# A change to a kernel

A Trainium2 kernel in raw Bass. Each change is traced through the code before it is run; then its result is given, and at the end why.

## The inputs

From the reference program:

~~~python
D_MODEL = 1024
BATCH = 1
SEQ = 256
DEPTH = 1
MEM_LEN = 256
GLA_HEADS = 4
GLA_DK = 64
GLA_DV = 128
GLA_RANK = 16
GLA_TAU = 16.0
GLA_CHUNK = 64
GLA_QK = GLA_HEADS * GLA_DK
GLA_V = GLA_HEADS * GLA_DV
FOX_HEADS = 4
FOX_HD = 128
FOX_W = FOX_HEADS * FOX_HD
FOX_BLOCK = 128
MEM_HEADS = 4
MEM_HD = 128
MEM_W = MEM_HEADS * MEM_HD
N_BRANCH = 3
BRANCH_W = 512
D_FF = -(-8 * D_MODEL // (3 * 256)) * 256
EPS = 1e-6
IN_SIZES = (GLA_QK, GLA_QK, GLA_V, GLA_V, GLA_RANK,
            FOX_W, FOX_W, FOX_W, FOX_HEADS,
            MEM_W,
            N_BRANCH * D_MODEL)
IN_WIDTH = sum(IN_SIZES)
IN_OFFSETS = tuple(int(o) for o in np.cumsum(IN_SIZES)[:-1])
DEPTH_2 = 2
N_MIXERS = 2
NORM_EPS = 1e-6
NEG = -1e30
D_FF_2 = 4 * D_MODEL
RET_HEADS = 4
RET_DK = D_MODEL // RET_HEADS
RET_DV = 2 * RET_DK
RET_CHUNK = 128
RET_THETA = 10000.0
RET_IN = 2 * RET_HEADS * RET_DK + 2 * RET_HEADS * RET_DV
MOBA_HEADS = 8
MOBA_DH = D_MODEL // MOBA_HEADS
MOBA_BLOCK = 256
def setup_inputs(seed=0):
    out = dict(first_inputs(seed))
    for name, value in second_inputs(seed + 1).items():
        if name != "x":
            out[name + "_2"] = value
    return out
def setup_inputs(seed=0):
    import zlib
    import numpy as np
    out = dict(_drawn_inputs(seed))
    spreads = {}
    factors = {'g_gla_out': 35.448,
     'b_fox_f': 26.056,
     'g_fox_q': 104.588,
     'g_fox_k': 107.333,
     'g_mem': 8.0,
     'g_mem_q': 8.0,
     'g_mem_k': 8.0,
     'ln_mlp_post_1_2': 21.488,
     'b_gla_a': 3.072,
     'g_ffn': 8.0,
     'ln_mix_post_0_2': 42.184,
     'ln_mlp_pre_0_2': 37.408,
     'ln_mlp_post_0_2': 40.816,
     'ln_mix_pre_1_2': 3.489,
     'ln_mix_post_1_2': 44.016,
     'ln_mix_pre_0_2': 4.31,
     'ln_mlp_pre_1_2': 8.0}
    for name, (base, spread) in spreads.items():
        noise = np.random.default_rng([zlib.crc32(name.encode()), seed]).standard_normal(out[name].shape)
        drawn = base * np.exp(spread * noise) if base else spread * noise
        out[name] = __import__('jax').numpy.asarray(drawn.astype(out[name].dtype))
    for name, factor in factors.items():
        out[name] = (out[name] * factor).astype(out[name].dtype)
    return out
~~~

## The kernel

This version passes the check below. Parts that the changes do not touch are left out, as marked.

~~~python
from contextlib import ExitStack
import numpy as np
import concourse.bass as bass
from concourse import mybir
F32 = mybir.dt.float32
F32R = mybir.dt.float32r
U32 = mybir.dt.uint32
EXP_AND_LN = 6
ALU = mybir.AluOpType
ACT = mybir.ActivationFunctionType
AX = mybir.AxisListType
P = 128
TOK = 256
D = 1024
DK = D // P
C = 512
# ... lines 17 to 22 left out
HD = 128
RING = 4
GK = 4
# ... lines 26 to 28 left out
def plan():
    G, U, kts = {}, {}, []
# ... lines 31 to 63 left out
    return G, U, kts
G, U, KTS = plan()
NG = len(KTS)
UNITS = list(U)
GEND = {n: (G[UNITS[k + 1]] if k + 1 < len(UNITS) else NG) for k, n in enumerate(UNITS)}
def plan_drain():
    drain, count = {}, {"act": 0, "dve": 0}
    for n in UNITS:
        by = "dve" if n.startswith(("gate", "branch", "wout", "ffd", "reto", "down", "mobao")) else "act"
        drain[n] = (by, count[by])
        count[by] += 2
# ... lines 75 to 83 left out
IN_COLS = {"gqk": 0, "gv": 512, "gg": 1024, "fq": 1552, "fk": 2064, "fv": 2576, "mq": 3092}
GATE_COL = {"gla": 3604, "fox": 3604 + D, "mem": 3604 + 2 * D}
BRANCH_ROW = {"gla": 0, "fox": 1, "mem": 2}
def plan_aux():
    plan, used = {}, [0] * 4
    def use(name, banks, first=0):
# ... lines 90 to 96 stand in the diff
    use("gaT", [1])
    use("z", [0])
    use("mkT", [2, 3])
    use("foxcum", [1])
    use("cum", [2])
    use("suf", [3])
# ... lines 103 to 150 left out
AUX = plan_aux()
# ... lines 152 to 171 left out
    at = 0
# ... lines 173 to 199 left out
CPACK = pack_constants()
GAIN_COLS = {}
# ... lines 202 to 206 left out
NGAIN = _at
# ... lines 208 to 221 left out
def build(nc, wstream, x_in, mem_in, cpack, gpack, wsmall, w_a2, b_a, b_fox, b_gate, post, rett, mobat, dmask, out):
    ctx = ExitStack()
    with ctx:
        KB = 1024
        BASE = 16640
        def at(name, shape, kb, dt=F32):
            return nc.alloc_sbuf_tensor_at(name, shape, dt, offset=BASE + int(kb * KB))
        raw = at("raw", [P, RING, GK, C], 0)
        Wh = at("Wh", [P, RING, GK, C], 32, F32R)
        Wl = at("Wl", [P, RING, GK, C], 64, F32R)
# ... lines 232 to 234 left out
        cst = at("cst", [P, CPACK.shape[1]], 120)
        gains = at("gains", [P, NGAIN], 124.25)
        sc = at("sc", [P, NSCAL], 124.5)
        grow = at("grow", [P, D], 127)
        R = 131
        memTh = at("memTh", [P, DK, TOK], R, F32R)
        memTl = at("memTl", [P, DK, TOK], R + 8, F32R)
# ... lines 242 to 275 left out
        mrows = at("mrows", [P, 2, D], R + 52)
# ... lines 277 to 281 left out
        RQ = at("RQ", [P, 2, D], R)
        RK = at("RK", [P, 2, D], R + 8)
# ... lines 284 to 287 left out
        RV = at("RV", [P, 4, 2, C], R + 32)
        ryTl = at("ryTl", [P, 16, TOK], R + 32, F32R)
        RG = at("RG", [P, 4, 2, C], R + 48)
        rtab = at("rtab", [P, 2, 2, 256], R + 64)
        rscT = at("rscT", [P, 4, 384], R + 64)
        rdm = at("rdm", [P, 4, 384], R + 70)
        rtmp = at("rtmp", [P, 2, C], 127)
        rge = at("rge", [P, 2, C], 127)
        hTh = at("hTh", [P, MLPK, TOK], R, F32R)
        hTl = at("hTl", [P, MLPK, TOK], R + 32, F32R)
# ... lines 298 to 304 stand in the diff
        BK = at("BK", [P, 2, 2, C], R + 8)
        byTh = at("byTh", [P, 8, TOK], R, F32R)
        byTl = at("byTl", [P, 8, TOK], R + 8, F32R)
        BV = at("BV", [P, 2, 2, C], R + 16)
        bqT = at("bqT", [P, 8, TOK], R + 24)
        bkT = at("bkT", [P, 8, TOK], R + 32)
        bprob = at("bprob", [P, 4, 2, TOK], R + 40)
# ... lines 312 to 315 left out
        ps = [ctx.enter_context(nc.psum_tensor(f"ps{i}", [P, C], F32)) for i in range(4)]
        aux = [ctx.enter_context(nc.psum_tensor(f"aux{i}", [P, C], F32)) for i in range(4)]
        def K(name, a=0, b=None):
            o, w = CONST[name]
            return cst[:, o + a:o + (w if b is None else b)]
        def gcol(name, k=0):
            o, _ = GAIN_COLS[name]
            return gains[:, o + k:o + k + 1]
        def S(name, a=0, b=None):
# ... lines 325 to 328 left out
        def sem(name):
            if name not in sems:
                sems[name] = ctx.enter_context(nc.semaphore(name))
            return sems[name]
        landed = [sem(f"landed{i}") for i in range(RING)]
        hi_ready = sem("hi_ready")
        lo_ready = sem("lo_ready")
        gran_used = sem("gran_used")
        half_done = sem("half_done")
        drained = {"act": sem("drained_act"), "dve": sem("drained_dve")}
        aux_ready = [sem(f"aux_ready{i}") for i in range(4)]
        aux_free = [sem(f"aux_free{i}") for i in range(4)]
        x_rows = x_in.rearrange("(t p) d -> p t d", p=P)
# ... lines 342 to 347 stand in the diff
            else:
                eng.wait_ge(gran_used, GEND[name])
        def wait_drained(eng, name, t):
            eng.wait_ge(drained[DRAIN[name][0]], reads(name, t))
        def ss_count(p, n, t):
            return 2 * t + n + 1 if p == "p4" else 2 * n + t + 1
        def bank(name, t):
            return ps[2 * (U[name] % 2) + t][:, :]
        def wait_aux(eng, name, b=0):
            k, n = AUX[(name, b)]
            eng.wait_ge(aux_ready[k], n)
            return aux[k]
        def wait_read(eng, name, b=0):
            k, n = AUX[(name, b)]
            eng.wait_ge(aux_free[k], n)
        def free(ins, name, b=0):
# ... lines 364 to 380 stand in the diff
                    sp.wait_ge(lo_ready, i * RING + (j + 1 - RING))
                    sp.dma_start(raw[:, j, :, :], by_ring[i, j]).then_inc(landed[j], 16)
            for g in range(NG // RING * RING, NG):
                sp.wait_ge(lo_ready, g + 1 - RING)
                sp.dma_start(raw[:, g % RING, :, :], wstream[g]).then_inc(landed[g % RING], 16)
            for t in range(2):
                for n in range(2):
                    sp.wait_ge(sem("x6_rows"), 2 * t + n + 1)
                    sp.dma_start(out_rows[:, t, n * C:(n + 1) * C], x[:, t, n * C:(n + 1) * C]).then_inc(sem("out_done"), 16)
            sp.wait_ge(sem("out_done"), 64)
        @block.gpsimd
        def _(pool):
# ... lines 393 to 398 left out
            def times_head(rows, key):
                pool.wait_ge(sem("norm_rstd"), NORMS[key])
                v = per_head(rows)
                return nc.gpsimd.tensor_tensor(v, v, S(f"{key}_rstd").unsqueeze(2).broadcast_to([P, 8, HD]), ALU.mult)
            def head_norm(key, unit, rows, before):
# ... lines 404 to 406 left out
                nc.gpsimd.tensor_tensor(sq[:, :, :], rows[:, :, :], rows[:, :, :], ALU.mult).then_inc(sem(f"{key}_sq"), 1)
                power(key, 8)
                times_head(rows, key).then_inc(sem(f"{key}_unit"), 1)
            pool.wait_ge(sem("mem_in1"), 16)
# ... lines 411 to 422 left out
            for e in range(3):
                nc.gpsimd.tensor_tensor(gla_e[:, 1 + e, :, :], gla_e[:, 1 + e, :, :],
                                        GQK[:, :, 0:256] if e == 0 else GQK[:, :, 256:512],
                                        ALU.mult).then_inc(sem("gla_in"), 1)
            pool.wait_ge(sem("gg_rec"), 1)
            wait_drained(pool, "gg", 1)
            nc.gpsimd.tensor_tensor(GG[:, :, :], GG[:, :, :], gexp[:, :, :], ALU.mult).then_inc(sem("gg_silu"), 1)
# ... lines 430 to 432 left out
            nc.gpsimd.tensor_tensor(sq[:, :, :], go[:, :, :], go[:, :, :], ALU.mult).then_inc(sem("go_sq"), 1)
            power("go", 8)
            pool.wait_ge(sem("gg_silu"), 1)
            nc.gpsimd.tensor_tensor(GG[:, :, :], go[:, :, :], GG[:, :, :], ALU.mult).then_inc(sem("go_gated"), 1)
# ... lines 437 to 450 left out
            def swiglu(n, count):
                pool.wait_ge(sem("lsig_ready"), count + 2)
                gup = gu[:, n % 2, :, 0:256]
                nc.gpsimd.tensor_tensor(gup, gup, gu[:, n % 2, :, 256:512], ALU.mult).then_inc(sem("ff_prod"), 1)
                pool.wait_ge(sem("ff_prod"), count + 1)
                pool.wait_ge(sem("ff_rec"), count + 1)
                nc.gpsimd.tensor_tensor(gup, gup, fe[:, n % 2, :, :], ALU.mult).then_inc(sem("ff_h"), 1)
# ... lines 458 to 462 left out
            pool.wait_ge(gran_used, G["ret0"])
            pool.dma_start(rtab[:, :, :, :], rett).then_inc(sem("rtab_in"), 16)
            pool.dma_start(rdm[:, :, :], dmask).then_inc(sem("rdm_in"), 16)
            for h in range(4):
                wait_drained(pool, f"ret{8 + h}", 1)
                pool.wait_ge(sem("rg_rec"), h + 1)
                nc.gpsimd.tensor_tensor(RG[:, h, :, :], RG[:, h, :, :], rge[:, :, :], ALU.mult).then_inc(sem("rg_silu"), 1)
# ... lines 470 to 472 left out
            pool.dma_start(grow[:, :], post[0:1, :].broadcast_to([P, D])).then_inc(sem("post_in"), 16)
            def after_mix(p, xk, nxt):
# ... lines 475 to 478 left out
                if nxt is not None:
                    pool.wait_ge(drained["dve"], nxt[1])
                    pool.dma_start(grow[:, :], post[nxt[0]:nxt[0] + 1, :].broadcast_to([P, D])).then_inc(sem("post_in"), 16)
# ... lines 482 to 498 left out
            def rope(k, unit, rows, key):
# ... lines 500 to 503 left out
                for m, (half, f) in enumerate(((0, cos), (1, sin), (1, cos), (0, sin))):
                    nc.gpsimd.tensor_tensor(btmp[:, m, :, :, :], halves[half], f, ALU.mult).then_inc(sem("rope_part"), 1)
                pool.wait_ge(sem("rope_part"), 4 * k + 4)
                nc.gpsimd.tensor_tensor(halves[0], btmp[:, 0, :, :, :], btmp[:, 1, :, :, :], ALU.subtract).then_inc(sem("rope_half"), 1)
# ... lines 508 to 517 left out
        def _(pe):
            def half_granule(slot, th, tl, kts, pair, t, first, last, ready=None):
                for j, kt in enumerate(kts):
                    if ready:
                        ready(kt)
                    for q, (a, w) in enumerate(((th, Wh), (th, Wl), (tl, Wh))):
                        mm = nc.tensor.matmul(ps[2 * pair + t][:, :], a[:, kt, t * P:(t + 1) * P], w[:, slot, j, :],
# ... lines 525 to 527 left out
            def granule(slot, lo_value, th, tl, kts, pair, first, last, read_out):
                pe.wait_ge(lo_ready, lo_value)
                for t in range(2):
                    if first:
                        read_out(t)
                    mm = half_granule(slot, th, tl, kts, pair, t, first, last)
                    if t == 0 and last:
                        mm.then_inc(half_done, 1)
                mm.then_inc(gran_used, 1)
# ... lines 537 to 551 left out
            def tile_by_tile(steps, before, steps0=None, ready=None):
                assert len(steps) <= RING
                for t in range(2):
                    for k, (name, g, (th, tl)) in enumerate(steps0 if steps0 and t == 0 else steps):
                        if (t, k) in before:
                            before[(t, k)]()
                        if t == 0:
                            pe.wait_ge(lo_ready, g + 1)
                        if g == G[name]:
                            bank_read(name)(t)
                        mm = half_granule(g % RING, th, tl, kts_of(name, g), U[name] % 2, t, g == G[name], g == GEND[name] - 1,
                                          ready if t == 0 and name == steps[0][0] else None)
                        if t == 1:
                            mm.then_inc(gran_used, 1)
                        elif g == GEND[name] - 1:
                            mm.then_inc(half_done, 1)
# ... lines 568 to 570 left out
            def open_aux(name, b=0):
                k, n = AUX[(name, b)]
                if n > 1:
                    pe.wait_ge(aux_free[k], n - 1)
                return aux[k]
            def done(ins, name, b=0):
                ins.then_inc(aux_ready[AUX[(name, b)][0]], 1)
            def turn(name, b, blocks):
                o = open_aux(name, b)
                for at, src in blocks:
                    tr = nc.tensor.transpose(o[0:src.shape[1], at:at + P], src, ident)
                done(tr, name, b)
            def turn_rows(name, rows, b):
                turn(name, b, [(kk * TOK + t * P, rows[:, t, (2 * b + kk) * P:(2 * b + kk + 1) * P])
                               for kk in range(2) for t in range(2)])
            def turn_tile(name, rows, ready, t):
                for b in range(2):
                    ready(t, b)
                    turn(name, 2 * t + b, [(j * P, rows[:, t, (4 * b + j) * P:(4 * b + j + 1) * P]) for j in range(4)])
# ... lines 590 to 592 left out
                return lambda: wait_operand(name, (b,))
            def begin(names, name, rows, ready):
                tile_by_tile(steps_of(names, (xTh, xTl)),
                             {(0, 0): half_ready(name, 0), (0, 1): half_ready(name, 1), (0, 2): next_tile(name, rows, ready, 1),
                              (1, 0): half_ready(name, 2), (1, 1): half_ready(name, 3)})
            def wait_operand(name, banks):
                for b in banks:
# ... lines 600 to 634 stand in the diff
            def narrow():
                pe.wait_ge(sem("cst_in"), 16)
                wait_operand("xT", range(4))
                pe.wait_ge(sem("wsm_lo"), 1)
                o = open_aux("small")
                for k in range(DK):
                    nc.tensor.matmul(o[0:20, :], wsmh[:, k, :], xT[:, :, k, :], start=(k == 0), stop=False, skip_group_check=True)
                    mm = nc.tensor.matmul(o[0:20, 0:TOK], wsml[:, k, :], xTh[:, k, :], start=False, stop=(k == DK - 1),
                                          skip_group_check=True)
                done(mm, "small")
            product("mv", (memTh, memTl), before={0: turn_x, 1: narrow})
            wait_read(pe, "small")
            o = open_aux("rows20")
            for t in range(2):
                at0 = slice(t * P, (t + 1) * P)
                nc.tensor.matmul(o[:, 32 * t:32 * t + 20], narT[:, 0, at0], ident[0:20, 0:20], start=True, stop=False)
                mm = nc.tensor.matmul(o[:, 32 * t:32 * t + 20], narT[:, 1, at0], ident[0:20, 0:20], start=False, stop=True)
            done(mm, "rows20")
            def turn_ga():
                pe.wait_ge(sem("ga_rows"), 2)
                turn("gaT", 0, [(t * P, S("ga", 17 * t, 17 * t + 17)) for t in range(2)])
# ... lines 656 to 659 left out
            for t in range(2):
                mm = nc.tensor.matmul(o[:, t * 256:(t + 1) * 256], gaT[:, t * P:(t + 1) * P], wa2[:, :], start=True, stop=True)
            done(mm, "z")
            def turn_mk_and_sums():
                pe.wait_ge(sem("mk_unit"), 1)
                for b in range(2):
                    turn_rows("mkT", MK, b)
# ... lines 667 to 669 left out
                mm = nc.tensor.matmul(o[:, 4:8], K("ones"), S("lf", 0, 4), start=False, stop=True, skip_group_check=True)
# ... lines 671 to 673 left out
            for name, mat in (("cum", "chunk_upto"), ("suf", "chunk_after")):
                o = open_aux(name)
                for t in range(2):
                    mm = nc.tensor.matmul(o[:, t * 256:(t + 1) * 256], K(mat), gla_e[:, 0, t, :], start=True, stop=True)
                done(mm, name)
            o = open_aux("dec")
            for pr in range(2):
                for t in range(2):
                    mm = nc.tensor.matmul(o[:, 4 * pr + 2 * t:4 * pr + 2 * t + 2], gla_e[:, 0, t, pr * P:(pr + 1) * P],
# ... lines 683 to 696 left out
            for t in range(2):
                for pr in range(2):
                    at0 = (2 * t + pr) * P
                    for odd in range(2):
                        r = 64 * odd
                        mm = nc.tensor.matmul(of[odd][:, at0:at0 + P], gkT[r:r + 64, pr, t * P:(t + 1) * P],
# ... lines 703 to 707 left out
            for b, chunks in enumerate(((0, 2), (1,))):
                o = open_aux("cs", b)
                for c in chunks:
                    t, s0 = c // 2, 64 * (c % 2)
                    for h in range(4):
                        r, pr = 64 * (h % 2), h // 2
                        at0 = (c // 2) * 256 + pr * P
                        mm = nc.tensor.matmul(o[r:r + 64, at0:at0 + P], gla_e[s0:s0 + 64, 3, t, 64 * h:64 * h + 64],
# ... lines 716 to 728 left out
            for c in (1, 2, 3):
                t, half = c // 2, c % 2
                i0 = t * P + 64 * half
                for pr in range(2):
                    at0 = (2 * t + pr) * P
                    for odd in range(2):
                        r = 64 * odd
                        mm = nc.tensor.matmul(of[odd][64 * half:64 * half + 64, at0:at0 + P], gqT[r:r + 64, pr, i0:i0 + 64],
# ... lines 737 to 741 left out
            def scores(name, h, qT, kT, h0=0):
                o = open_aux(name, h + h0)
                for t in range(2):
                    mm = nc.tensor.matmul(o[:, t * TOK:(t + 1) * TOK], qT[:, h + h0, t * P:(t + 1) * P], kT[:, h + h0, :],
# ... lines 746 to 751 left out
            def attend(name, h, v, pT, causal=False):
                o = open_aux(name, h)
                for ks in range(2):
                    q0 = P if causal and ks else 0
                    mm = nc.tensor.matmul(o[:, q0:TOK], v(ks), pT[:, h % 4, ks, q0:TOK], start=(ks == 0), stop=(ks == 1))
# ... lines 757 to 762 left out
            def turn_mem():
                for h in range(4):
                    turn_probs("mpT", h, prob, "m_prob")
# ... lines 766 to 785 left out
            for h in range(4):
# ... lines 787 to 793 left out
                mm = nc.tensor.matmul(o[:, TOK + P:2 * TOK], lf1, K("upto"), start=False, stop=True)
# ... lines 795 to 998 left out
        def _(act):
# ... lines 1000 to 1007 left out
            def sigmoid(rows, count, signal):
                act.wait_ge(sem("lsig_ready"), count)
                nc.scalar.activation(rows, rows, ACT.Exp).then_inc(signal, 1)
            def split(g, i=None):
# ... lines 1012 to 1015 left out
                act.wait_ge(landed[slot], land if i is None else i * 16 + land)
                if g >= RING:
                    act.wait_ge(gran_used, used if i is None else i * RING + used)
                nc.scalar.activation(Wh[:, slot, 0:nk, :], raw[:, slot, 0:nk, :], ACT.Copy).then_inc(hi_ready, 1)
# ... lines 1020 to 1027 left out
            def rows(name, dst, key):
                def go():
                    act.wait_ge(sem("norm_rstd"), NORMS[key])
                    for t in range(2):
                        wait_unit(act, name, t)
                        nc.scalar.activation(dst(t), bank(name, t), ACT.Copy,
                                             scale=S(f"{key}_rstd", t, t + 1)).then_inc(drained["act"], 1)
                return go
            def high(name, b, dst, kts, gain=None):
                o = wait_aux(act, name, b)
                if gain is None:
                    nc.scalar.activation(dst[:, kts[0]:kts[-1] + 1, :], o[:, 0:TOK * len(kts)], ACT.Copy)\
                        .then_inc(sem(f"{name}_hi"), 1)
                    return
                for j, kt in enumerate(kts):
                    nc.scalar.activation(dst[:, kt, :], o[:, j * TOK:(j + 1) * TOK], ACT.Copy,
                                         scale=gcol(gain, kt)).then_inc(sem(f"{name}_hi"), 1)
            def high_tile(name, t, dst, gain=None):
                for b in (2 * t, 2 * t + 1):
                    o = wait_aux(act, name, b)
                    k0 = 4 * (b - 2 * t)
                    if gain is None:
                        nc.scalar.activation(dst[:, k0:k0 + 4, t * P:(t + 1) * P], o[:, :].rearrange("p (k t) -> p k t", t=P),
                                             ACT.Copy).then_inc(sem(f"{name}_hi"), 1)
                        continue
                    for j in range(4):
                        nc.scalar.activation(dst[:, k0 + j, t * P:(t + 1) * P], o[:, j * P:(j + 1) * P], ACT.Copy,
                                             scale=gcol(gain, k0 + j)).then_inc(sem(f"{name}_hi"), 1)
# ... lines 1056 to 1065 left out
                high_tile(name, 1, xTh, gain)
            squared = []
            def square(scratch, src, total, signal, count, scale=1.0):
                if squared:
                    act.wait_ge(*squared.pop())
                nc.scalar.activation(scratch, src, ACT.Square, scale=scale, accum_out=total).then_inc(signal, 1)
                squared.append((signal, count))
# ... lines 1073 to 1095 stand in the diff
            nc.scalar.activation(wsmh[:, :, :], wsm[:, :, :], ACT.Copy).then_inc(sem("wsm_hi"), 1)
            for b in range(4):
                high("xT", b, xTh, (2 * b, 2 * b + 1), "g_mix")
            split(3)
            square_sums("x0", x, junk[:, :])
            unit("mk", rows("mk", lambda t: MK[:, t, :], "mem"))
            def narrow_rows():
                o = wait_aux(act, "small")
                free(nc.scalar.activation(narT[:, :, :], o[0:20, :], ACT.Copy), "small")
            def forget_logs():
                wait_read(act, "rows20")
                link(nc.scalar.activation(S("ffa"), S("ffz"), ACT.Abs))
                link(nc.scalar.activation(S("ffa"), S("ffa"), ACT.Exp, scale=-1.0))
                nc.scalar.activation(S("ffl"), S("ffa"), ACT.Ln, bias=1.0).then_inc(sem("ffl"), 1)
            unit("mv", narrow_rows, rows("mv", lambda t: MV[:, t, :], "mem"))
            forget_logs()
            def ga_turned():
                o = wait_aux(act, "gaT")
                free(nc.scalar.activation(gaT[:, :], o[0:17, 0:TOK], ACT.Copy), "gaT")
# ... lines 1115 to 1117 left out
            link(nc.scalar.activation(gla_e[:, 2, :, :], gla_e[:, 1, :, :], ACT.Exp, scale=-1.0))
            nc.scalar.activation(gla_e[:, 3, :, :], gla_e[:, 2, :, :], ACT.Ln, bias=1.0).then_inc(sem("gla_l"), 1)
            def mk_turned():
                for b in range(2):
                    o = wait_aux(act, "mkT", b)
                    free(nc.scalar.activation(mkT[:, 2 * b:2 * b + 2, :], o[:, :], ACT.Copy, scale=gcol("g_mk")), "mkT", b)
# ... lines 1124 to 1126 left out
            nc.scalar.activation(gla_e[:, 1, :, :], o[:, :], ACT.Exp, scale=tau)
# ... lines 1128 to 1140 left out
            def gg_rows():
                act.wait_ge(sem("norm_rstd"), NORMS["x0"])
                for t in range(2):
                    wait_unit(act, "gg", t)
                    nc.scalar.activation(gexp[:, t, :], bank("gg", t), ACT.Abs, scale=S("x0_rstd", t, t + 1))
                    nc.scalar.activation(GG[:, t, :], bank("gg", t), ACT.Copy,
                                         scale=S("x0_rstd", t, t + 1)).then_inc(drained["act"], 1)
# ... lines 1148 to 1192 left out
            def mem_high():
                for h in range(4):
                    high("moT", h, yT["mem"][0], (h,))
# ... lines 1196 to 1235 left out
            def ff(n, i=None):
                name = f"ffn{n}"
                split(G[name] + RING, i)
                count = n if i is None else i * 2 + n
                if n >= 2 or i is not None:
                    act.wait_ge(sem("ff_h"), count - 1)
                for t in range(2):
# ... lines 1243 to 1247 left out
                    nc.scalar.activation(fe[:, n % 2, t, :], o[:, 0:256], ACT.Abs,
                                         scale=S("x1_rstd", t, t + 1)).then_inc(sem("ff_abs"), 1)
                    nc.scalar.activation(gu[:, n % 2, t, :], o[:, :], ACT.Copy,
                                         scale=S("x1_rstd", t, t + 1)).then_inc(drained["act"], 1)
# ... lines 1252 to 1353 left out
            def mlp(m, xname, p, after, gain):
                act.wait_ge(sem(f"{xname}_rows"), 4)
                square_sums(xname, x, junk[:, :])
                def up(n, i=None):
# ... lines 1358 to 1360 left out
                    for t in range(2):
# ... lines 1362 to 1365 left out
                        nc.scalar.activation(hrow[:, n % 2, t, :], bank(name, t), ACT.Relu,
                                             scale=S(f"{xname}_rstd", t, t + 1)).then_inc(drained["act"], 1)
# ... lines 1368 to 1403 left out
            def bq_turned(j):
                for b in range(2):
                    o = wait_aux(act, f"bqT{j}", b)
                    free(nc.scalar.activation(bqT[:, 4 * j + 2 * b:4 * j + 2 * b + 2, :], o[:, :], ACT.Copy,
                                              scale=float(HD) ** -0.5), f"bqT{j}", b)
# ... lines 1409 to 1447 left out
        def _(dve):
# ... lines 1449 to 1453 left out
            def split(g, i=None):
# ... lines 1455 to 1457 left out
                dve.wait_ge(hi_ready, g + 1 if i is None else i * RING + (g + 1))
                nc.vector.tensor_tensor(Wl[:, slot, 0:nk, :], raw[:, slot, 0:nk, :], Wh[:, slot, 0:nk, :].bitcast(F32),
                                        ALU.subtract).then_inc(lo_ready, 1)
# ... lines 1461 to 1468 left out
            def low(name, b, dst, hi, kts, gain=None):
                k, _ = AUX[(name, b)]
                o = aux[k]
                hb = f32(hi)
                if gain is None:
                    dve.wait_ge(sem(f"{name}_hi"), b + 1)
                    i = nc.vector.tensor_tensor(dst[:, kts[0]:kts[-1] + 1, :], per_kt(o, len(kts)), hb[:, kts[0]:kts[-1] + 1, :],
                                                ALU.subtract)
                else:
                    dve.wait_ge(sem(f"{name}_hi"), kts[-1] + 1)
                    for j, kt in enumerate(kts):
                        i = nc.vector.scalar_tensor_tensor(out=dst[:, kt, :], in0=o[:, j * TOK:(j + 1) * TOK],
                                                           scalar=gcol(gain, kt), in1=hb[:, kt, :],
                                                           op0=ALU.mult, op1=ALU.subtract)
                i.then_inc(aux_free[k], 1)
            def f32(t):
                return t[:, :, :].bitcast(F32)
            def low_tile(name, t, dst, hi, gain=None):
                at_t = slice(t * P, (t + 1) * P)
                for b in (2 * t, 2 * t + 1):
                    k, _ = AUX[(name, b)]
# ... lines 1490 to 1494 left out
                    else:
                        for j in range(4):
                            i = nc.vector.scalar_tensor_tensor(out=dst[:, k0 + j, at_t], in0=aux[k][:, j * P:(j + 1) * P],
                                                               scalar=gcol(gain, k0 + j), in1=f32(hi)[:, k0 + j, at_t],
                                                               op0=ALU.mult, op1=ALU.subtract)
                    i.then_inc(aux_free[k], 1)
# ... lines 1501 to 1511 left out
            def power_in(key, n, width, need):
                dve.wait_ge(sem(f"{key}_ss"), need)
                nc.vector.tensor_scalar(S(f"{key}_var", 0, n), S(f"{key}_ss", 0, n), 1.0 / width, EPS, ALU.mult, ALU.add)\
                    .then_inc(sem("norm_var"), 1)
            def head_sums(key):
                dve.wait_ge(sem(f"{key}_sq"), 1)
                link(nc.vector.tensor_reduce(S(f"{key}_ss"), sq[:, :, :].rearrange("p t (h d) -> p (t h) d", d=HD), AX.X, ALU.add))
                nc.vector.tensor_scalar(S(f"{key}_var"), S(f"{key}_ss"), 1.0 / HD, EPS, ALU.mult, ALU.add)\
                    .then_inc(sem("norm_var"), 1)
            def log_sigmoid(rows, z, count):
                dve.wait_ge(sem("log_ready"), count)
                nc.vector.scalar_tensor_tensor(out=rows, in0=z, scalar=0.0, in1=rows, op0=ALU.min, op1=ALU.subtract)\
                    .then_inc(sem("lsig_ready"), 1)
            def x_stats(k):
                power_in(k, 2, D, 2)
            def turned(name, b, dst, scale=None):
                o = wait_aux(dve, name, b)
                if scale is None:
                    free(nc.vector.tensor_copy(dst, o[:, :]), name, b)
# ... lines 1531 to 1552 stand in the diff
            nc.vector.tensor_tensor(wsml[:, :, :], wsm[:, :, :], f32(wsmh), ALU.subtract).then_inc(sem("wsm_lo"), 1)
            for b in range(4):
                low("xT", b, xTl, xTh, (2 * b, 2 * b + 1), "g_mix")
            split(3)
            nc.vector.tensor_scalar(S("gmq_s"), gcol("g_mq"), float(HD) ** -0.5, None, ALU.mult).then_inc(sem("q_gains"), 1)
            nc.vector.tensor_scalar(S("gfq_s"), gcol("g_fq"), float(HD) ** -0.5, None, ALU.mult).then_inc(sem("q_gains"), 1)
            x_stats("x0")
            unit("mk")
            head_sums("mk")
            def narrow():
# ... lines 1563 to 1566 left out
                for t in range(2):
                    nc.vector.tensor_scalar(S("ga", 17 * t, 17 * t + 16), o[:, 32 * t:32 * t + 16], S("x0_rstd", t, t + 1), None,
                                            ALU.mult).then_inc(sem("ga_rows"), 1)
                for t in range(2):
                    i = nc.vector.scalar_tensor_tensor(out=S("ffz", 4 * t, 4 * t + 4), in0=o[:, 32 * t + 16:32 * t + 20],
                                                       scalar=S("x0_rstd", t, t + 1), in1=S("b_fox"), op0=ALU.mult, op1=ALU.add)
# ... lines 1573 to 1575 left out
                nc.vector.scalar_tensor_tensor(out=S("lf"), in0=S("ffz"), scalar=0.0, in1=S("ffl"), op0=ALU.min,
                                               op1=ALU.subtract).then_inc(sem("lf"), 2)
                dve.wait_ge(sem("lf"), 2)
                nc.vector.tensor_scalar(S("nlf"), S("lf"), -1.0, None, ALU.mult).then_inc(sem("nlf"), 1)
            unit("mv")
# ... lines 1581 to 1628 left out
            def normed(k, h, pr, rec, total, widths):
                link(nc.vector.reciprocal(rec(0, 2), total(0, 2)))
                for t in range(2):
                    v = pr[:, h % 4, t, 0:widths[t]]
                    nc.vector.tensor_scalar(v, v, rec(t, t + 1), None, ALU.mult).then_inc(sem(f"{k}_prob"), 1)
# ... lines 1634 to 1638 left out
            def gate_rows(b, n):
                def go():
                    k = 3 * n + BRANCHES.index(b)
                    dve.wait_ge(sem(f"bias{k % 2}"), 16 * (k // 2 + 1))
                    for t in range(2):
                        wait_unit(dve, f"gate_{b}{n}", t)
                        nc.vector.scalar_tensor_tensor(out=gate[b][:, t, :], in0=bank(f"gate_{b}{n}", t),
                                                       scalar=S("x0_rstd", t, t + 1), in1=grow[:, (k % 2) * C:(k % 2 + 1) * C],
                                                       op0=ALU.mult, op1=ALU.add).then_inc(sem("gate_z"), 1)
# ... lines 1648 to 1650 left out
            def gate_lsig(b, n, t):
                dve.wait_ge(sem("gate_log"), 2 * (3 * n + BRANCHES.index(b)) + t + 1)
                nc.vector.scalar_tensor_tensor(out=gate[b][:, t, :], in0=gate[b][:, t, :], scalar=0.0,
                                               in1=bank(f"gate_{b}{n}", t), op0=ALU.min,
                                               op1=ALU.subtract).then_inc(drained["dve"], 1)
# ... lines 1656 to 1672 left out
            def mem_low():
                for h in range(4):
                    low("moT", h, yT["mem"][1], yT["mem"][0], (h,))
# ... lines 1676 to 1961 left out
def kernel(**inputs):
    import concourse.bacc as _bacc
    from concourse.bass_utils import run_bass_kernel_spmd as _run
    I = {k: np.asarray(v) for k, v in inputs.items()}
# ... lines 1966 to 1996 left out
    gpack = np.concatenate([cols(I[k].reshape(-1)) for k in (
        "g_mix", "g_mem", "g_ffn", "ln_mix_pre_0_2", "ln_mlp_pre_0_2", "ln_mix_pre_1_2", "ln_mlp_pre_1_2",
        "g_gla_out", "g_fox_q", "g_fox_k", "g_mem_q", "g_mem_k")], axis=1)
# ... lines 2000 to 2014 left out
~~~

## The check

Each version is built for the chip and then run in the instruction-level simulator with its race detector on. The run must end, and the outputs must be finite and agree with the reference within bounds. A version can fail by a data race, a semaphore race, a deadlock, NaN or inf, wrong values, a read of memory that it has not written, or a refusal by the build. The simulator fills memory that was never written with NaN and refuses most reads of bytes that still belong to an earlier tile.

## Change 1, to the kernel above

~~~diff
--- before.py
+++ after.py
@@ -90,7 +90,7 @@
         for b, bank in enumerate(banks):
             used[bank] += 1
             plan[(name, first + b)] = (bank, used[bank])
-    use("memT", [0, 1, 2, 3])
+    use("memT", [0, 1, 2, 3, 0])
     use("xT", [0, 1, 2, 3])
     use("small", [0])
     use("rows20", [1])
@@ -298,7 +298,7 @@
         hrow = at("hrow", [P, 2, 2, C], R + 64)
         junk = at("junk", [P, D], R + 72)
         junk2 = at("junk2", [P, D], R + 44)
-        warm = at("warm", [P, C], R + 64, F32R)
+        warm = at("warm", [P, TOK], R + 64, F32R)
         yg = at("yg", [P, 2, D], R + 64)
         ygr = at("ygr", [P, 2, D], R + 48)
         BQ = at("BQ", [P, 2, 2, C], R)
@@ -342,6 +342,8 @@
         out_rows = out.rearrange("(t p) d -> p t d", p=P)
         mem_rows = mem_in.rearrange("(t p) d -> p t d", p=P)
         block = ctx.enter_context(nc.Block())
+        MEM_BLOCKS = [(0, (0, 1)), (0, (2, 3)), (1, (0, 1, 2, 3)), (0, (4, 5, 6, 7)), (1, (4, 5, 6, 7))]
+        MEM_BANK = {(t, kt): b for b, (t, kts) in enumerate(MEM_BLOCKS) for kt in kts}
         def wait_unit(eng, name, t):
             if t == 0:
                 eng.wait_ge(half_done, U[name] + 1)
@@ -364,17 +366,17 @@
             return ins.then_inc(aux_free[AUX[(name, b)][0]], 1)
         @block.sync
         def _(sp):
-            sp.dma_start(gains[:, :], gpack).then_inc(sem("gains_in"), 16)
-            sp.dma_start(cst[:, 0:P], cpack[:, 0:P]).then_inc(sem("ident_in"), 16)
-            sp.dma_start(mrows[:, :, 0:C], mem_rows[:, :, 0:C]).then_inc(sem("mem_in0"), 16)
-            sp.dma_start(raw[:, 0, 0:2, :], wstream[0, :, 0:2, :]).then_inc(sem("first_in"), 16)
-            sp.dma_start(mrows[:, :, C:D], mem_rows[:, :, C:D]).then_inc(sem("mem_in1"), 16)
+            sp.dma_start(mrows[:, 0, :], mem_rows[:, 0, :]).then_inc(sem("mem_in0"), 16)
+            sp.dma_start(raw[:, 0, 0:1, :], wstream[0, :, 0:1, :]).then_inc(sem("first_in0"), 16)
+            sp.dma_start(raw[:, 0, 1:2, :], wstream[0, :, 1:2, :]).then_inc(sem("first_in1"), 16)
             sp.dma_start(raw[:, 0, 2:4, :], wstream[0, :, 2:4, :]).then_inc(landed[0], 16)
-            sp.dma_start(raw[:, 1, :, :], wstream[1]).then_inc(landed[1], 16)
+            sp.dma_start(mrows[:, 1, :], mem_rows[:, 1, :]).then_inc(sem("mem_in1"), 16)
+            sp.dma_start(raw[:, 1, 0:2, :], wstream[1, :, 0:2, :]).then_inc(sem("second_in"), 16)
+            sp.dma_start(raw[:, 1, 2:4, :], wstream[1, :, 2:4, :]).then_inc(landed[1], 16)
             sp.dma_start(raw[:, 2, :, :], wstream[2]).then_inc(landed[2], 16)
             sp.dma_start(x[:, :, :], x_rows).then_inc(sem("x_in"), 16)
+            sp.dma_start(raw[:, 3, :, :], wstream[3]).then_inc(landed[3], 16)
             sp.dma_start(cst[:, P:], cpack[:, P:]).then_inc(sem("cst_in"), 16)
-            sp.dma_start(raw[:, 3, :, :], wstream[3]).then_inc(landed[3], 16)
             by_ring = wstream[0:NG // RING * RING].rearrange("(i j) p k c -> i j p k c", j=RING)
             with sp.Fori(1, NG // RING) as i:
                 for j in range(RING):
@@ -600,35 +602,49 @@
                     wait_read(pe, name, b)
             def keep_warm(count):
                 for _ in range(count):
-                    nc.tensor.matmul(bank("mv", 0), warm[:, 0:P], warm[:, :], start=True, stop=True)
-            def first_unit():
-                for g in range(2):
-                    for half in range(2):
-                        if half == 0:
-                            pe.wait_ge(sem("lo_half"), g + 1)
-                        else:
-                            pe.wait_ge(lo_ready, g + 1)
-                        wait_operand("memT", (2 * g + half,))
-                        for j in (2 * half, 2 * half + 1):
-                            for t in range(2):
-                                for q, (a, w) in enumerate(((memTh, Wh), (memTh, Wl), (memTl, Wh))):
-                                    mm = nc.tensor.matmul(bank("mk", t), a[:, 4 * g + j, t * P:(t + 1) * P], w[:, g, j, :],
-                                                          start=(g == 0 and j == 0 and q == 0), stop=(g == 1 and j == 3 and q == 2))
-                                if g == 1 and j == 3 and t == 0:
-                                    mm.then_inc(half_done, 1)
-                    mm.then_inc(gran_used, 1)
+                    nc.tensor.matmul(bank("mv", 0)[:, 0:TOK], warm[:, 0:P], warm[:, :], start=True, stop=True)
+            def first_block(kt, t):
+                wait_read(pe, "memT", MEM_BANK[(t, kt)])
+                for q, (a, w) in enumerate(((memTh, Wh), (memTh, Wl), (memTl, Wh))):
+                    mm = nc.tensor.matmul(bank("mk", t), a[:, kt, t * P:(t + 1) * P], w[:, kt // 4, kt % 4, :],
+                                          start=(kt == 0 and q == 0), stop=(kt == 7 and q == 2))
+                return mm
+            def turn_mem(b):
+                t, kts = MEM_BLOCKS[b]
+                pe.wait_ge(sem(f"mem_in{t}"), 16)
+                turn("memT", b, [(j * P, mrows[:, t, kt * P:(kt + 1) * P]) for j, kt in enumerate(kts)])
             pe.wait_ge(sem("warm_rows"), 1)
-            keep_warm(9)
+            keep_warm(14)
             pe.wait_ge(sem("ident_in"), 16)
-            for b in range(4):
-                if b == 2:
-                    keep_warm(6)
-                pe.wait_ge(sem(f"mem_in{b // 2}"), 16)
-                turn_rows("memT", mrows, b)
-            keep_warm(2)
-            first_unit()
+            turn_mem(0)
+            turn_mem(1)
+            keep_warm(4)
+            for kt in range(4):
+                if kt < 2:
+                    pe.wait_ge(sem("lo_part"), kt + 1)
+                else:
+                    pe.wait_ge(lo_ready, 1)
+                if kt == 3:
+                    turn_mem(2)
+                    turn_mem(3)
+                first_block(kt, 0)
+            for kt in range(4):
+                mm = first_block(kt, 1)
+                if kt == 0:
+                    turn_mem(4)
+            mm.then_inc(gran_used, 1)
+            for half in range(2):
+                if half == 0:
+                    pe.wait_ge(sem("lo_part"), 3)
+                else:
+                    pe.wait_ge(lo_ready, 2)
+                for t in range(2):
+                    for kt in (4 + 2 * half, 5 + 2 * half):
+                        mm = first_block(kt, t)
+                    if half == 1 and t == 0:
+                        mm.then_inc(half_done, 1)
+            mm.then_inc(gran_used, 1)
             def turn_x():
-                wait_operand("memT", (2, 3))
                 pe.wait_ge(sem("x_in"), 16)
                 for b in range(4):
                     turn_rows("xT", x, b)
@@ -1073,23 +1089,33 @@
             def square_sums(key, rows_of, scratch):
                 for t in range(2):
                     square(scratch, rows_of[:, t, :], S(f"{key}_ss", t, t + 1), sem(f"{key}_ss"), t + 1)
+            nc.scalar.dma_start(gains[:, :], gpack).then_inc(sem("gains_in"), 16)
+            nc.scalar.dma_start(cst[:, 0:P], cpack[:, 0:P]).then_inc(sem("ident_in"), 16)
             nc.scalar.add_instruction(mybir.InstLoadActFuncSet(name=nc.get_next_instruction_name(), act_func_set_id=EXP_AND_LN,
                                                                engine=mybir.EngineType.Activation))
-            def split_half(g, half):
-                if g == 0 and half == 0:
-                    act.wait_ge(sem("first_in"), 16)
-                else:
-                    act.wait_ge(landed[g], 16)
-                ks = slice(2 * half, 2 * half + 2)
+            def split_part(g, kts):
+                arrived = {(0, 0): sem("first_in0"), (0, 1): sem("first_in1"), (0, 2): landed[0], (1, 0): sem("second_in"), (1, 2): landed[1]}
+                act.wait_ge(arrived[(g, kts[0])], 16)
+                ks = slice(kts[0], kts[-1] + 1)
                 nc.scalar.activation(Wh[:, g, ks, :], raw[:, g, ks, :], ACT.Copy)\
-                    .then_inc(hi_ready if half else sem("hi_half"), 1)
+                    .then_inc(hi_ready if kts[-1] == 3 else sem("hi_part"), 1)
+            def mem_high(b):
+                t, kts = MEM_BLOCKS[b]
+                o = wait_aux(act, "memT", b)
+                for j, kt in enumerate(kts):
+                    nc.scalar.activation(memTh[:, kt, t * P:(t + 1) * P], o[:, j * P:(j + 1) * P], ACT.Copy,
+                                         scale=gcol("g_mem", kt)).then_inc(sem("memT_hi"), 1)
             act.wait_ge(sem("gains_in"), 16)
-            for b in range(4):
-                high("memT", b, memTh, (2 * b, 2 * b + 1), "g_mem")
-                if b < 2:
-                    split_half(0, b)
-            split_half(1, 0)
-            split_half(1, 1)
+            mem_high(0)
+            split_part(0, (0,))
+            mem_high(1)
+            split_part(0, (1,))
+            split_part(0, (2, 3))
+            mem_high(2)
+            split_part(1, (0, 1))
+            mem_high(3)
+            mem_high(4)
+            split_part(1, (2, 3))
             split(2)
             square_sums("mem", mrows, junk[:, :])
             act.wait_ge(sem("small_in"), 64)
@@ -1531,22 +1557,35 @@
                 else:
                     free(nc.vector.tensor_scalar(dst, o[:, :], scale, None, ALU.mult), name, b)
             nc.vector.memset(S("ga"), 1.0).then_inc(sem("ga_ones"), 1)
-            def split_half(g, half):
-                if half == 0:
-                    dve.wait_ge(sem("hi_half"), g + 1)
+            def split_part(g, kts, count):
+                if kts[-1] == 3:
+                    dve.wait_ge(hi_ready, g + 1)
                 else:
-                    dve.wait_ge(hi_ready, g + 1)
-                ks = slice(2 * half, 2 * half + 2)
+                    dve.wait_ge(sem("hi_part"), count)
+                ks = slice(kts[0], kts[-1] + 1)
                 nc.vector.tensor_tensor(Wl[:, g, ks, :], raw[:, g, ks, :], Wh[:, g, ks, :].bitcast(F32), ALU.subtract)\
-                    .then_inc(lo_ready if half else sem("lo_half"), 1)
+                    .then_inc(lo_ready if kts[-1] == 3 else sem("lo_part"), 1)
+            def mem_low(b):
+                t, kts = MEM_BLOCKS[b]
+                k, _ = AUX[("memT", b)]
+                dve.wait_ge(sem("memT_hi"), sum(len(MEM_BLOCKS[n][1]) for n in range(b + 1)))
+                for j, kt in enumerate(kts):
+                    i = nc.vector.scalar_tensor_tensor(out=memTl[:, kt, t * P:(t + 1) * P], in0=aux[k][:, j * P:(j + 1) * P],
+                                                       scalar=gcol("g_mem", kt), in1=f32(memTh)[:, kt, t * P:(t + 1) * P],
+                                                       op0=ALU.mult, op1=ALU.subtract)
+                i.then_inc(aux_free[k], 1)
             nc.vector.memset(warm[:, :].bitcast(F32), 1.0).then_inc(sem("warm_rows"), 1)
             dve.wait_ge(sem("gains_in"), 16)
-            for b in range(4):
-                low("memT", b, memTl, memTh, (2 * b, 2 * b + 1), "g_mem")
-                if b < 2:
-                    split_half(0, b)
-            split_half(1, 0)
-            split_half(1, 1)
+            mem_low(0)
+            split_part(0, (0,), 1)
+            mem_low(1)
+            split_part(0, (1,), 2)
+            split_part(0, (2, 3), None)
+            mem_low(2)
+            split_part(1, (0, 1), 3)
+            mem_low(3)
+            mem_low(4)
+            split_part(1, (2, 3), None)
             split(2)
             power_in("mem", 2, D, 2)
             dve.wait_ge(sem("wsm_hi"), 1)
~~~

### Trace

1. Hunks in order.
- `plan_aux`: `memT` gets a fifth entry, on aux bank 0. Every later use of bank 0 gets a number one higher.
- `warm` shrinks from 512 to 256 columns, at the same offset.
- New tables `MEM_BLOCKS` and `MEM_BANK`.
- SP queue: `mrows` loads by token tile (`mem_in0`, `mem_in1`); raw slot 0 loads in three pieces (`first_in0`, `first_in1`, `landed[0]`) and slot 1 in two (`second_in`, `landed[1]`). Gains and identity loads leave SP, and slot 3 goes ahead of `cst_in`.
- PE: new `first_block` and `turn_mem(b)`; `first_unit` is removed, and so is the `memT` wait in `turn_x`.
- ACT: two DMAs, `split_part`, `mem_high(b)`. DVE: `split_part`, `mem_low(b)`.

2. Block tables. Blocks 0 to 4 are (t0: 0,1), (t0: 2,3), (t1: 0-3), (t0: 4-7), (t1: 4-7). All 16 (t, kt) pairs appear once. In `plan_aux` they become (0,1), (1,1), (2,1), (3,1), (0,2). `xT` becomes (0,3), (1,2), (2,2), (3,2). `turn` writes block j at `j * P`, so four blocks fill 512 columns, one bank. Both `mem_high` and `mem_low` read `o[:, j * P:(j + 1) * P]`, the same place.

3. Is aux bank 0 safely reused by block 4? `open_aux` sees n = 2 and waits `aux_free[0]` >= 1. That comes from the last instruction of `mem_low(0)`, which itself waited `memT_hi` >= 2, hence for both ACT reads of the bank. The transpose cannot meet either reader. Next, `xT` block 0 waits `aux_free[0]` >= 2, which only `mem_low(4)` raises. The DVE queue is strict FIFO by the Trainium skill's tensor engine page, so the counts arrive in that order.

4. Counts of `memT_hi`. ACT adds one per kt: 2, 2, 4, 4, 4. `mem_low` waits the cumulative sums 2, 4, 8, 12, 16. ACT runs `mem_high` in order 0 to 4 and DVE `mem_low` likewise, so each sum names exactly the right block.

5. Weight splits. `hi_part` is raised by (0,(0)), (0,(1)), (1,(0,1)), giving 1, 2, 3; DVE waits 1, 2, 3. `hi_ready` is raised by the parts ending in kt 3, giving 1 and 2; DVE waits `g + 1`. `lo_part` and `lo_ready` mirror this, and `split(2)` continues at 3. Arrival: the keys (0,0), (0,1), (0,2), (1,0), (1,2) match the five calls, each on its own semaphore, so no DMA increment stands in for another.

6. Does PE use a weight before it is split? kt 0 waits `lo_part` 1, kt 1 waits 2, kt 2 and 3 follow `lo_ready` 1. Group 1, half 0 waits `lo_part` 3 for kt 4, 5; half 1 waits `lo_ready` 2 for kt 6, 7. The index `kt // 4, kt % 4` gives slot 1, j 0 to 3. The wait on DVE also covers ACT's `Wh` write, since DVE waited for it.

7. Does PE use a `memTh`/`memTl` block early? `first_block` waits on `MEM_BANK`: (0,0) needs `aux_free[0]` >= 1, (0,2) `aux_free[1]` >= 1, (1,0) `aux_free[2]` >= 1, (0,4) `aux_free[3]` >= 1, (1,4) `aux_free[0]` >= 2. The increment sits on the last j of `mem_low`, and earlier j's precede it in the FIFO. By the end all five blocks have been awaited, so the wait removed from `turn_x` is already met, and `mv` reads complete operands.

8. Deadlock walk.
- PE turns 0 and 1, then needs `lo_part` 1. ACT: `mem_high(0)`, split 0; DVE: `mem_low(0)`, split 0. Met.
- ACT next: `mem_high(1)`, split (0,(1)), split (0,(2,3)), none needing later PE work. DVE follows, so `lo_ready` reaches 1.
- ACT stops at `mem_high(2)`. PE at kt 3 issues turns 2 and 3 before `first_block(3, 0)`; bank 2 and 3 have n = 1, so nothing blocks except `mem_in1`.
- The t = 1 kt 0 block waits `mem_low(2)`, now reachable. PE then issues turn 4, whose condition is already met.
- DVE's split (1,(0,1)) needs `hi_part` 3, which follows `mem_high(2)`. `mem_low(3)` and `mem_low(4)` need turns 3 and 4, both issued before PE waits on them. No cycle.

9. Accumulation. `bank("mk", t)` is ps[0] or ps[1], one per t, so `start` at kt 0 clears only that tile's bank. Each t sees kt 0 to 7, three products each, `stop` at kt 7. Interleaved transposes go to aux banks. `half_done` is raised on the t 0, kt 7 matmul; `gran_used` once after group 0 and once after group 1, as `wait_unit` expects.

10. Ring reuse. SP refills slot 0 after `lo_ready` >= 1 and slot 1 after 2. DVE's earlier part splits precede those increments in order, and ACT's raw reads precede the DVE ones. The pieces on `first_in0`, `first_in1` and `second_in` have landed by then, because ACT waited for each. `landed[0]` still gets 16 from the first load.

11. `mrows` readers. Turns 0, 1, 3 read tile 0 and wait `mem_in0`; turns 2, 4 read tile 1 and wait `mem_in1`. ACT's `square_sums("mem", ...)` follows `mem_high(4)`, whose `aux_ready[0]` >= 2 follows both PE waits. Pool's `pool.wait_ge(sem("mem_in1"), 16)` now means tile 1 instead of the second column half; what follows it is left out, and the printed lines show no Pool read of `mrows`.

12. Gains and identity. ACT issues both DMAs before its table load; the Trainium skill's DMA page allows plain DMAs from ACT. ACT and DVE wait `gains_in` before `gcol`; PE waits `ident_in` before the first transpose.

13. Could the names collide? `turn_mem`, `mem_high` and `mem_low` are defined again later in the same engine functions, without arguments. The new calls are made at once, before the later definitions rebind the names, and `first_block` calls none of them. Harmless.

14. `warm`: the memset covers all 256 columns and raises `warm_rows`. The dummy matmul takes 128 columns as weights and 256 moving into `bank("mv", 0)[:, 0:TOK]`; shapes agree. `mv` later writes that bank on the same engine.

15. Weighing. No printed line shows an unmet wait, miscount or early read. The riskiest access is the second transpose into aux bank 0, closed by `pe.wait_ge(aux_free[k], n - 1)` together with `mem_low(0)`'s increment. The remaining doubt lies in left-out lines that may rely on bank counts or old names. The forecast is a pass.

Verdict before the run: it passes the check (chance of passing: 87 in 100).

### Result

The version passed the check. It also gave the right result on a Trainium2 chip.

## Why change 1 passed

A near version failed with a data race:

~~~text
PsumBankConflict: PSUM bank conflict (core 0): DVE READ(aux0) and the earlier Activation READ(aux0) both use PSUM bank 4, partitions 0-31, and nothing orders them: the earlier instruction is Activation instruction #8 and engine DVE is only synchronized with Activation instructions through #3.
Prior Instruction I-5664 : ACT Activation wait:S[aux_ready0]>=1 out=[dt.float32r@memTh_58_set+768:[[2048, 128], [1, 128]]] in=[dt.float32@aux0_set+384:[[512, 128], [1, 128]], 0, dt.float32@gains_55_set+11:[[64, 128], [1, 1]], 0] func=ActivationFunctionType.Copy  update:S[memT_hi]++1
[cut]
~~~

From that version to this one (the hunks that bear on the fault; one other is left out):

~~~diff
--- before.py
+++ after.py
@@ -91,5 +91,5 @@
             used[bank] += 1
             plan[(name, first + b)] = (bank, used[bank])
-    use("memT", [0, 1, 2, 3])
+    use("memT", [0, 1, 2, 3, 0])
     use("xT", [0, 1, 2, 3])
     use("small", [0])
@@ -343,8 +343,6 @@
         mem_rows = mem_in.rearrange("(t p) d -> p t d", p=P)
         block = ctx.enter_context(nc.Block())
-        MEM_ORDER = [(0, 0), (0, 1), (0, 2), (0, 3), (1, 0), (1, 1), (1, 2), (1, 3),
-                     (0, 4), (0, 5), (1, 4), (1, 5), (0, 6), (0, 7), (1, 6), (1, 7)]
-        def mem_count(t, kt):
-            return sum(k % 4 != 3 for _, k in MEM_ORDER[:MEM_ORDER.index((t, kt)) + 1])
+        MEM_BLOCKS = [(0, (0, 1)), (0, (2, 3)), (1, (0, 1, 2, 3)), (0, (4, 5, 6, 7)), (1, (4, 5, 6, 7))]
+        MEM_BANK = {(t, kt): b for b, (t, kts) in enumerate(MEM_BLOCKS) for kt in kts}
         def wait_unit(eng, name, t):
             if t == 0:
@@ -607,21 +605,18 @@
                     nc.tensor.matmul(bank("mv", 0)[:, 0:TOK], warm[:, 0:P], warm[:, :], start=True, stop=True)
             def first_block(kt, t):
-                if kt % 4 == 3:
-                    wait_read(pe, "memT", 2 * t + kt // 4)
-                else:
-                    pe.wait_ge(sem("mem_lo"), mem_count(t, kt))
+                wait_read(pe, "memT", MEM_BANK[(t, kt)])
                 for q, (a, w) in enumerate(((memTh, Wh), (memTh, Wl), (memTl, Wh))):
                     mm = nc.tensor.matmul(bank("mk", t), a[:, kt, t * P:(t + 1) * P], w[:, kt // 4, kt % 4, :],
                                           start=(kt == 0 and q == 0), stop=(kt == 7 and q == 2))
                 return mm
-            def turn_mem(t, b):
+            def turn_mem(b):
+                t, kts = MEM_BLOCKS[b]
                 pe.wait_ge(sem(f"mem_in{t}"), 16)
-                turn("memT", 2 * t + b, [(j * P, mrows[:, t, (4 * b + j) * P:(4 * b + j + 1) * P]) for j in range(4)])
+                turn("memT", b, [(j * P, mrows[:, t, kt * P:(kt + 1) * P]) for j, kt in enumerate(kts)])
             pe.wait_ge(sem("warm_rows"), 1)
             keep_warm(14)
             pe.wait_ge(sem("ident_in"), 16)
-            turn_mem(0, 0)
-            keep_warm(2)
-            turn_mem(0, 1)
+            turn_mem(0)
+            turn_mem(1)
             keep_warm(4)
             for kt in range(4):
@@ -1103,21 +1100,21 @@
                 nc.scalar.activation(Wh[:, g, ks, :], raw[:, g, ks, :], ACT.Copy)\
                     .then_inc(hi_ready if kts[-1] == 3 else sem("hi_part"), 1)
-            def mem_high(blocks):
-                for t, kt in blocks:
-                    o = wait_aux(act, "memT", 2 * t + kt // 4)
-                    nc.scalar.activation(memTh[:, kt, t * P:(t + 1) * P], o[:, (kt % 4) * P:(kt % 4 + 1) * P], ACT.Copy,
+            def mem_high(b):
+                t, kts = MEM_BLOCKS[b]
+                o = wait_aux(act, "memT", b)
+                for j, kt in enumerate(kts):
+                    nc.scalar.activation(memTh[:, kt, t * P:(t + 1) * P], o[:, j * P:(j + 1) * P], ACT.Copy,
                                          scale=gcol("g_mem", kt)).then_inc(sem("memT_hi"), 1)
             act.wait_ge(sem("gains_in"), 16)
-            mem_high(MEM_ORDER[0:2])
+            mem_high(0)
             split_part(0, (0,))
-            mem_high(MEM_ORDER[2:3])
+            mem_high(1)
             split_part(0, (1,))
-            mem_high(MEM_ORDER[3:4])
             split_part(0, (2, 3))
-            mem_high(MEM_ORDER[4:8])
+            mem_high(2)
             split_part(1, (0, 1))
-            mem_high(MEM_ORDER[8:12])
+            mem_high(3)
+            mem_high(4)
             split_part(1, (2, 3))
-            mem_high(MEM_ORDER[12:16])
             split(2)
             square_sums("mem", mrows, junk[:, :])
@@ -1569,25 +1566,25 @@
                 nc.vector.tensor_tensor(Wl[:, g, ks, :], raw[:, g, ks, :], Wh[:, g, ks, :].bitcast(F32), ALU.subtract)\
                     .then_inc(lo_ready if kts[-1] == 3 else sem("lo_part"), 1)
-            def mem_low(blocks):
-                for t, kt in blocks:
-                    n = MEM_ORDER.index((t, kt)) + 1
-                    k, _ = AUX[("memT", 2 * t + kt // 4)]
-                    dve.wait_ge(sem("memT_hi"), n)
-                    nc.vector.scalar_tensor_tensor(out=memTl[:, kt, t * P:(t + 1) * P], in0=aux[k][:, (kt % 4) * P:(kt % 4 + 1) * P],
-                                                   scalar=gcol("g_mem", kt), in1=f32(memTh)[:, kt, t * P:(t + 1) * P], op0=ALU.mult,
-                                                   op1=ALU.subtract).then_inc(aux_free[k] if kt % 4 == 3 else sem("mem_lo"), 1)
+            def mem_low(b):
+                t, kts = MEM_BLOCKS[b]
+                k, _ = AUX[("memT", b)]
+                dve.wait_ge(sem("memT_hi"), sum(len(MEM_BLOCKS[n][1]) for n in range(b + 1)))
+                for j, kt in enumerate(kts):
+                    i = nc.vector.scalar_tensor_tensor(out=memTl[:, kt, t * P:(t + 1) * P], in0=aux[k][:, j * P:(j + 1) * P],
+                                                       scalar=gcol("g_mem", kt), in1=f32(memTh)[:, kt, t * P:(t + 1) * P],
+                                                       op0=ALU.mult, op1=ALU.subtract)
+                i.then_inc(aux_free[k], 1)
             nc.vector.memset(warm[:, :].bitcast(F32), 1.0).then_inc(sem("warm_rows"), 1)
             dve.wait_ge(sem("gains_in"), 16)
-            mem_low(MEM_ORDER[0:2])
+            mem_low(0)
             split_part(0, (0,), 1)
-            mem_low(MEM_ORDER[2:3])
+            mem_low(1)
             split_part(0, (1,), 2)
-            mem_low(MEM_ORDER[3:4])
             split_part(0, (2, 3), None)
-            mem_low(MEM_ORDER[4:8])
+            mem_low(2)
             split_part(1, (0, 1), 3)
-            mem_low(MEM_ORDER[8:12])
+            mem_low(3)
+            mem_low(4)
             split_part(1, (2, 3), None)
-            mem_low(MEM_ORDER[12:16])
             split(2)
             power_in("mem", 2, D, 2)
~~~

The change could most easily have broken where ACT and DVE both read one `memT` bank. The rule, given by the message and by the Trainium skill's PSUM page, is that two engines touching one PSUM bank and quadrant need an order, reads against reads included.

In the near version, aux0 held kt 0 to 3 of token tile 0. ACT read them in pieces (`mem_high(MEM_ORDER[0:2])`, then `[2:3]`, then `[3:4]`), while DVE's `dve.wait_ge(sem("memT_hi"), n)` released each read after only its own block. The named ACT read is `aux0_set+384` into `memTh_58_set+768`, which is kt 3. From #8 back to #3, the printed ACT order is kt 3, a split, kt 2, a split, kt 1, kt 0. So DVE had likely waited only for count 1 and was reading kt 0.

Here `MEM_BLOCKS` makes a bank the unit: banks hold 2, 2, 4, 4 and 4 blocks. `dve.wait_ge(sem("memT_hi"), sum(len(MEM_BLOCKS[n][1]) for n in range(b + 1)))` waits for 2, 4, 8, 12, 16, so every ACT read of the bank is over first.

The fifth block reuses aux0. `pe.wait_ge(aux_free[k], n - 1)` waits for 1, raised by the last read of `mem_low(0)`; ACT then waits `aux_ready[0]` for 2.

The trace in hindsight. Steps 3 and 4 decided it: the sums 2, 4, 8, 12, 16 recount correctly, and step 3 says that `mem_low(0)` "waited `memT_hi` >= 2, hence for both ACT reads of the bank". That is the line that keeps ACT and DVE apart. The trace used it against the second transpose, and left unasked whether ACT and DVE reads of one bank may overlap, which is where the near version broke.



Step 9's "ps[0] or ps[1]" rests on the left-out value of `U["mk"]`. Step 11 left Pool's lines after `mem_in1` open, and step 15 left-out bank counts and names; the clean run settles these for the simulator, and the right result on the chip agrees.

To carry over. When work on a PSUM bank is cut into smaller pieces shared by ACT and DVE, check that the second engine's wait covers all the first engine's reads of that bank, not just the piece it needs; disjoint columns and reads against reads still conflict.
